# A change to a kernel

A Trainium2 kernel in Tile. Each change is traced through the code before it is run; then its result is given, and at the end why.

## The inputs

From the reference program:

~~~python
D_MODEL = 1024
BATCH = 1
SEQ = 256
DEPTH = 1
GRID_W = 64
CTX_LEN = 256
HEAD_DIM = 64
KV_HEADS = 2
A_HEADS = 8
B_HEADS = 8
GROUP = A_HEADS // KV_HEADS
Q_BLOCK = 128
WINDOW = 128
BAND = Q_BLOCK + 2 * WINDOW
ROPE_HALF = HEAD_DIM // 2
ROPE_THETA = 10000.0
N_EXPERTS = 32
TOP_K = 4
D_EXPERT = D_MODEL
SWIGLU_ALPHA = 1.702
SWIGLU_LIMIT = 7.0
RMS_EPS = 1e-6
ATTN_SCALE = HEAD_DIM ** -0.5
NEG_INF = -1e30
KV_W = KV_HEADS * HEAD_DIM
Q_A = A_HEADS * HEAD_DIM
Q_B = B_HEADS * HEAD_DIM
KV_COLS = 4 * KV_W
IN_COLS = KV_COLS + Q_A + Q_B + 2 * D_MODEL
kernel_name = 'hybrid_gated_gqa_window_moe_dit_block'
_drawn_inputs = setup_inputs
def setup_inputs(seed: int = 0) -> dict:
    key = jax.random.key(seed)
    ks = jax.random.split(key, 22)
    L, D = DEPTH, D_MODEL
    def nrm(k, shape, scale):
        return jax.random.normal(k, shape, jnp.float32) * scale
    return {
        'x': nrm(ks[0], (BATCH, SEQ, D), 1.0),
        'c': nrm(ks[1], (BATCH, D), 1.0),
        'ctx': nrm(ks[2], (BATCH, CTX_LEN, D), 1.0),
        'c_ctx': nrm(ks[3], (D,), 1.0),
        'w_mod': nrm(ks[4], (L, D, 6 * D), 0.5 * D ** -0.5),
        'b_mod': nrm(ks[5], (L, 6 * D), 0.01),
        'norm1_g': 1.0 + nrm(ks[6], (L, D), 0.02),
        'norm2_g': 1.0 + nrm(ks[7], (L, D), 0.02),
        'w_in': nrm(ks[8], (L, D, IN_COLS), D ** -0.5),
        'q_norm_g': 1.0 + nrm(ks[9], (L, HEAD_DIM), 0.02),
        'k_norm_g': 1.0 + nrm(ks[10], (L, HEAD_DIM), 0.02),
        'sink': nrm(ks[11], (L, B_HEADS), 0.5),
        'w_br_a': nrm(ks[12], (L, Q_A, D), Q_A ** -0.5),
        'w_br_b': nrm(ks[13], (L, Q_B, D), Q_B ** -0.5),
        'w_o': nrm(ks[14], (L, D, D), D ** -0.5),
        'w_router': nrm(ks[15], (L, D, N_EXPERTS), D ** -0.5),
        'b_router': nrm(ks[16], (L, N_EXPERTS), 0.01),
        'w_e1': nrm(ks[17], (L, N_EXPERTS, D, 2 * D_EXPERT), D ** -0.5),
        'b_e1': nrm(ks[18], (L, N_EXPERTS, 2 * D_EXPERT), 0.01),
        'w_e2': nrm(ks[19], (L, N_EXPERTS, D_EXPERT, D), D_EXPERT ** -0.5),
        'b_e2': nrm(ks[20], (L, N_EXPERTS, D), 0.01),
        'final_g': 1.0 + nrm(ks[21], (D,), 0.02),
    }
def setup_inputs(seed=0):
    import zlib
    import numpy as np
    out = dict(_drawn_inputs(seed))
    spreads = {}
    factors = {'ctx': 2.775,
     'b_mod': 3.109,
     'norm1_g': 8.0,
     'norm2_g': 3.688,
     'q_norm_g': 8.0,
     'k_norm_g': 8.0,
     'sink': 8.0,
     'b_router': 4.85,
     'b_e1': 23.485,
     'b_e2': 64.0,
     'final_g': 7.346}
    for name, (base, spread) in spreads.items():
        noise = np.random.default_rng([zlib.crc32(name.encode()), seed]).standard_normal(out[name].shape)
        drawn = base * np.exp(spread * noise) if base else spread * noise
        out[name] = __import__('jax').numpy.asarray(drawn.astype(out[name].dtype))
    for name, factor in factors.items():
        out[name] = (out[name] * factor).astype(out[name].dtype)
    return out
~~~

## The kernel

This version passes the check below. Parts that the changes do not touch are left out, as marked.

~~~python
from contextlib import ExitStack
import concourse.bass as bass
import concourse.tile as tile
from concourse import mybir
from concourse._compat import with_exitstack
F32 = mybir.dt.float32
F32R = mybir.dt.float32r
BF16 = mybir.dt.bfloat16
I32 = mybir.dt.int32
AF = mybir.ActivationFunctionType
ALU = mybir.AluOpType
AX = mybir.AxisListType
# ... lines 13 to 21 left out
N_RING_A = 5
N_RING_B = 8
C_ID, C_IOTA, C_BD, C_BD2, C_TRI, C_COS, C_SIN, C_MK, C_END = 0, 128, 192, 320, 834, 322, 578, 962, 1218
C_KEEP = 192
V_CC, V_N1G, V_N2G, V_QG, V_BM, V_END = 0, 16, 24, 32, 36, 84
@with_exitstack
def tile_dit_block(ctx: ExitStack, tc: tile.TileContext, xcT, consts, small, rows,
                   w_mod, w_in, w_br, w_o, w_r, w1, b1, w2, b2, out):
    nc = tc.nc
    ctx.enter_context(tc.manual_schedule())
    per = ctx.enter_context(tc.tile_pool(name="per", bufs=1))
    ring_a = ctx.enter_context(tc.tile_pool(name="ring_a", bufs=N_RING_A))
    dram = ctx.enter_context(tc.tile_pool(name="dram", bufs=1, space=DRAM))
    late = ExitStack()
    pieces = []
    for i in range(8):
        pieces.append(("mod0", i, w_mod[i]))
    def ins(*ids):
        pieces.extend(("in", i, w_in[i]) for i in ids)
    def mods(*ids):
        pieces.extend(("mod", i, w_mod[8 + i]) for i in ids)
    ins(2, 6, 3, 7), mods(0), ins(4, 8), mods(1), ins(5, 9, 0, 1), mods(2), ins(10), mods(3), ins(11)
    mods(4, 5), ins(12)
    mods(6, 7, 8), ins(13), mods(9, 10, 11, 12)
    pieces.append(("br", 0, w_br[0]))
    mods(13)
    pieces.append(("br", 1, w_br[1]))
    mods(14, 15)
    for i in range(2, 4):
        pieces.append(("br", i, w_br[i]))
    for i in range(4):
        pieces.append(("wo", i, w_o[i]))
    def w1s(e, ks):
        pieces.extend(("w1", (e, k), w1[e, k]) for k in ks)
    def w2s(e):
        pieces.extend(("w2", (e, k), w2[e, k]) for k in range(4))
    w1s(0, range(8))
    for e in range(NE - 2):
        w1s(e + 1, range(2))
        w2s(e)
        w1s(e + 1, range(2, 8))
# ... lines 63 to 82 stand in the diff
    def take(kind, idx):
        return held[kind, idx][0]
    def done(kind, idx):
# ... lines 86 to 109 stand in the diff
    keep = per.tile([128, C_KEEP], F32, name="keep")
    nc.sync.dma_start(out=keep, in_=consts[:, 0:C_KEEP])
    ident, iota = keep[:, C_ID:C_ID + 128], keep[:, C_IOTA:C_IOTA + 64]
    tanh = [per.tile([128, 4, 256], F32, name=f"tanh{i}", tag="t4", bufs=4) for i in range(4)]
    tmk = tanh[2].rearrange("p a b -> p (a b)")[:, 0:C_END - C_TRI]
    sinkb = f1.tile([128, 8], F32, name="sinkb")
    def const(c, n):
        return cst[:, c - C_KEEP:c - C_KEEP + n]
    bd, bd2 = const(C_BD, 128), const(C_BD2, 2)
    cos, sin = const(C_COS, 256), const(C_SIN, 256)
    ones = per.tile([128, 128], F32, name="ones")
    nc.vector.memset(ones, 1.0)
    ones_b = per.tile([128, 128], BF16, name="ones_b")
    nc.vector.memset(ones_b, 1.0)
    eps = per.tile([128, 1], F32, name="eps")
    nc.vector.memset(eps, EPS)
    tri = per.tile([128, 128], BF16, name="tri")
    id_b = f1.tile([128, 128], BF16, name="id_b")
    mk_b = f1.tile([128, 2, 128], BF16, name="mk_b")
    junk = per.tile([128, 1], F32, name="junk")
    cc = sm[:, V_CC:V_CC + 16].rearrange("p (k r) -> p k r", r=2)
    th = f1.tile([128, 8, 2], F32, name="th")
    nc.scalar.activation(out=th, in_=cc, func=AF.Tanh, scale=0.5)
    cmod = f1.tile([128, 8, 32], F32, name="cmod", tag="t1", bufs=5)
    nc.vector.memset(cmod, 0.0)
    nc.vector.scalar_tensor_tensor(out=th, in0=th, scalar=1.0, in1=cc, op0=ALU.add, op1=ALU.mult)
    nc.vector.tensor_scalar(out=cmod[:, :, 0:2], in0=th, scalar1=0.5, scalar2=None, op0=ALU.mult)
    ssp = ps1.tile([128, 512], F32, name="ssp", tag="y")
    for k in range(8):
        sq = f1.tile([128, 256], F32, name="sq", tag="t1", bufs=5)
        v = xn[0][:, k, :]
# ... lines 141 to 145 left out
    def inv_norm(ps):
        r = f1.tile([128, 256], F32, name="rinv", tag="t1", bufs=5)
        nc.scalar.activation(out=r, in_=ps, func=AF.Sqrt, bias=eps, scale=1.0 / 1024)
# ... lines 149 to 151 left out
    for k in range(8):
        v = xn[0][:, k, :]
        (nc.gpsimd if k >= 6 else nc.vector).tensor_tensor(out=v, in0=v, in1=rinv, op=ALU.mult)
    mod_ps = ps1.tile([128, 512], F32, name="mod", tag="tp", bufs=3)
    for k in range(8):
# ... lines 157 to 161 left out
        if k == 3:
            nc.sync.dma_start(out=cst, in_=consts[:, C_KEEP:C_TRI])
            nc.sync.dma_start(out=tmk, in_=consts[:, C_TRI:C_END])
            nc.sync.dma_start(out=sinkb, in_=rows[0:1, 0:8].to_broadcast([128, 8]))
        if k == 4:
            nc.sync.dma_start(out=xn[1], in_=xcT[1])
            for h in range(2):
# ... lines 169 to 172 left out
                nc.scalar.copy(out=crow[:, 512 * h:512 * h + 512], in_=cps)
    msb = per.tile([128, 512], F32, name="msb", tag="msb")
    nc.vector.tensor_copy(msb, mod_ps)
    mtp = ps1.tile([128, 4, 128], F32, name="mtp", tag="tp", bufs=3)
    for b in range(4):
        nc.tensor.transpose(mtp[:, b, :], msb[:, 128 * b:128 * b + 128], ident)
    mod0 = f1.tile([128, 2, 16], F32, name="mod0")
# ... lines 180 to 184 left out
    moda = per.tile([128, 32], F32, name="moda")
# ... lines 186 to 190 left out
    def mod_end(t):
        mod_left[t // 2] -= 1
        while mod_first[0] < 16 and not mod_left[mod_first[0]]:
# ... lines 194 to 200 left out
    def mod_p():
        t, w = mod_start()
        nc.gpsimd.tensor_tensor(out=w, in0=w, in1=crow, op=ALU.mult)
        mod_sum.append((t, w))
# ... lines 205 to 208 left out
    a1 = f1.tile([128, 2, 8], F32, name="a1")
# ... lines 210 to 212 left out
    h_hi = [hx_hi, f1.tile([128, 8, 256], F32R, name="hc_hi", tag="hc", bufs=2)]
    h_lo = [hx_lo, f1.tile([128, 8, 256], F32R, name="hc_lo", tag="hc", bufs=2)]
    def modulate(r, ks):
        for k in ks:
            v = xn[r][:, k, :]
            if r == 0:
# ... lines 219 to 222 left out
                nc.vector.tensor_tensor(out=h_lo[r][:, k, :], in0=v, in1=h_hi[r][:, k, :].bitcast(F32),
                                        op=ALU.subtract)
            else:
# ... lines 226 to 228 left out
                lo_pend.append(k)
    lo_pend = []
    def modulate_lo():
        while lo_pend:
            k = lo_pend.pop(0)
            nc.vector.scalar_tensor_tensor(out=h_lo[1][:, k, :], in0=xn[1][:, k, :], scalar=mod0[:, 1, k:k + 1],
                                           in1=h_hi[1][:, k, :].bitcast(F32), op0=ALU.add, op1=ALU.subtract)
    n_split = [0]
    def split(src, share):
        n = n_split[0]
        n_split[0] += 1
        hl = per.tile([128, 2048], F32R, name="whl", tag="whl", bufs=3)
        hi, lo = hl[:, 0:1024], hl[:, 1024:2048]
        nc.scalar.copy(out=hi, in_=src)
        (nc.vector if n % share == share - 1 else nc.gpsimd).tensor_tensor(out=lo, in0=src, in1=hi.bitcast(F32),
                                                               op=ALU.subtract)
        return hi, lo
    def mm3(ps, lt, rt, start, stop):
        nc.tensor.matmul(ps, lt[0], rt[0], start=start, stop=False)
        nc.tensor.matmul(ps, lt[0], rt[1], start=False, stop=False)
        nc.tensor.matmul(ps, lt[1], rt[0], start=False, stop=stop)
# ... lines 250 to 252 left out
    halves += [("br", i, b) for i, b in br_order] + [("wo", i, b) for i in range(4) for b in range(2)]
# ... lines 254 to 265 left out
    def proj(i, b, rs, ps=None, between=None, mid=None):
        w = weights("in", i, b, 8)
        if ps is None:
            n_proj[0] += 1
            if n_proj[0] % 2:
                ps = ps1.tile([128, 512], F32, name="mm", tag="mm")
            else:
                ps = ps1.tile([128, 512], F32, name="mm", tag="s", bufs=3)
        for r in rs:
            for k in range(8):
                mm3(ps[:, 256 * r:256 * r + 256], [t[:, k, :] for t in w],
                    (h_hi[r][:, k, :], h_lo[r][:, k, :]), k == 0, k == 7)
            if mid and r == rs[0]:
                mid()
        if between:
            between()
        after("in", i, b)
        return ps
    shuf = [(i + 16) % 32 for i in range(32)]
    vt = f1.tile([128, 4, 256], F32, name="vt")
    ssq = ps1.tile([128, 24], F32, name="ssq", tag="y")
    LO, HI = slice(0, 64), slice(64, 128)
    def rotate(dst, src, nm):
        c, s = rope[nm]
        sh = f1.tile([128, 256], F32, name="sh", tag="t1", bufs=5)
        nc.vector.stream_shuffle(out=sh, in_=src, mask=shuf)
        nc.vector.tensor_tensor(out=dst, in0=src, in1=c, op=ALU.mult)
        nc.vector.tensor_tensor(out=sh, in0=sh, in1=s, op=ALU.mult)
        nc.vector.tensor_tensor(out=dst, in0=dst, in1=sh, op=ALU.add)
    sq_pend = []
    def flush_sq():
        while sq_pend:
            c, sq = sq_pend.pop(0)
            for qt in range(2):
                nc.tensor.matmul(ssq[:, 8 * qt + 2 * c:8 * qt + 2 * c + 2], sq[:, 128 * qt:128 * qt + 128], bd2,
                                 start=True, stop=True)
    q_pend = []
# ... lines 303 to 312 stand in the diff
        if len(sq_pend) > 1:
            flush_sq()
        if c < 4:
            sq = f1.tile([128, 256], F32, name="sqq", tag="t1", bufs=5)
            nc.scalar.activation(out=sq, in_=ps[:, 0:256], func=AF.Square)
            sq_pend.append((c, sq))
        q = f1.tile([128, 256], F32, name="q", tag="t1", bufs=5)
        rotate(q, ps[:, 0:256], "q" if c < 4 else "b")
# ... lines 321 to 331 stand in the diff
    def scores(u, i):
# ... lines 333 to 343 stand in the diff
        st = f1.tile([128, 4], F32, name="st", tag="st", bufs=12)
        nc.vector.reduce_max(st[:, 0:1], ps, axis=AX.X)
        p = P_t[u][:, i, :]
        if br == 0:
            col = 2 * c + kv
            nc.vector.tensor_tensor(out=st[:, 1:2], in0=st[:, 0:1], in1=nrs[:, 8 * qt + col:8 * qt + col + 1], op=ALU.mult)
            nc.scalar.activation(out=p, in_=ps, func=AF.Exp, bias=st[:, 1:2],
                                 scale=rs[:, 8 * qt + col:8 * qt + col + 1], accum_out=st[:, 2:3])
        else:
            h = 4 * kv + c
            nc.vector.tensor_scalar(out=st[:, 1:2], in0=st[:, 0:1], scalar1=-0.125,
                                    scalar2=nsink[:, h:h + 1], op0=ALU.mult, op1=ALU.min)
            nc.scalar.activation(out=p, in_=ps, func=AF.Exp, bias=st[:, 1:2], scale=0.125,
                                 accum_out=st[:, 2:3])
            nc.scalar.activation(out=st[:, 3:4], in_=sinkb[:, h:h + 1], func=AF.Exp, bias=st[:, 1:2])
        norm_pend.append((u, st))
        st_t[u, i] = st
        norm_p(1)
    norm_pend = []
    st_t = {}
    def norm_p(left=0):
        while len(norm_pend) > left:
            u, st = norm_pend.pop(0)
            if u >= 4:
                nc.vector.tensor_tensor(out=st[:, 2:3], in0=st[:, 2:3], in1=st[:, 3:4], op=ALU.add)
            nc.vector.reciprocal(st[:, 2:3], st[:, 2:3])
    def turn(u, i):
        qt, kv = divmod(i, 2)
        if i == 0:
            PT_t[u] = f1.tile([128, 2, 4, 256], F32, name="PT", tag="hc", bufs=2)
        p = P_t[u][:, i, :]
# ... lines 375 to 377 left out
        dst = PT_t[u][:, kv, :, 128 * qt:128 * qt + 128]
        if i % 2:
            nc.vector.tensor_copy(dst, tp)
        else:
            nc.scalar.copy(out=dst, in_=tp)
    def weigh(u):
        br = u // 4
        y = ps1.tile([128, 512], F32, name="y", tag="y")
        for qt in range(2):
            for kv in range(2):
                nc.tensor.matmul(y[64 * kv:64 * kv + 64, 256 + 128 * qt:384 + 128 * qt],
                                 st_t.pop((u, 2 * qt + kv))[:, 2:3].to_broadcast([128, 64]), ident,
                                 start=True, stop=True)
        for kc in range(4):
            for kv in range(2):
                nc.tensor.matmul(y[64 * kv:64 * kv + 64, 0:256],
                                 vt[:, kc, 128 * br + 64 * kv:128 * br + 64 * kv + 64],
                                 PT_t[u][:, kv, kc, :], start=(kc == 0), stop=(kc == 3))
        r = f1.tile([128, 256], F32, name="r", tag="t1", bufs=5)
        y_pend.extend([
            lambda: nc.scalar.copy(out=r, in_=y[:, 256:512]),
            lambda: nc.vector.tensor_tensor(out=r, in0=y[:, 0:256], in1=r, op=ALU.mult),
            lambda: nc.scalar.copy(out=y_hi[:, u, :], in_=r),
            lambda: nc.vector.tensor_tensor(out=y_lo[:, u, :], in0=r, in1=y_hi[:, u, :].bitcast(F32),
                                            op=ALU.subtract)])
    y_pend = []
    def y_steps(n):
        for _ in range(min(n, len(y_pend))):
            y_pend.pop(0)()
    def gate(m):
        ps = proj(6 + m // 2, m % 2, (0,), between=q_store)
        nc.scalar.activation(out=tanh[m // 4][:, m % 4, :], in_=ps[:, 0:256], func=AF.Tanh, scale=0.5)
    prep(0)
    modulate(0, range(4))
    prep(1)
    modulate(0, range(4, 8))
    prep(2)
    rope = {"b": (cos, sin)}
    def rope_table(nm, col):
        tb = rope_t[nm]
        for j, t in enumerate((cos, sin)):
            nc.vector.tensor_scalar(out=tb[:, j, :], in0=t, scalar1=sm[:, V_QG + col + j:V_QG + col + j + 1],
                                    scalar2=None, op0=ALU.mult)
# ... lines 421 to 428 stand in the diff
            nc.vector.tensor_copy(tri, tmk[:, 0:128])
            nc.vector.tensor_scalar(out=nsink, in0=sinkb, scalar1=-1.0, scalar2=None, op0=ALU.mult)
            nc.vector.tensor_copy(id_b, ident)
            nc.vector.tensor_copy(mk_b, tmk[:, 128:384].rearrange("p (a b) -> p a b", a=2))
            rope_table("k", 2)
        if c in (1, 2):
            for i in (2 * c - 2, 2 * c - 1):
                nc.scalar.activation(out=csq[i], in_=xn[1][:, 2 * i:2 * i + 2, :].rearrange("p a b -> p (a b)"),
                                     func=AF.Square)
        elif c == 3:
            for i in (0, 2):
                nc.gpsimd.tensor_tensor(out=csq[i], in0=csq[i], in1=csq[i + 1], op=ALU.add)
        elif c == 4:
            nc.gpsimd.tensor_tensor(out=csq[0], in0=csq[0], in1=csq[2], op=ALU.add)
        elif c == 5:
            csp = ps1.tile([128, 512], F32, name="csp", tag="tp", bufs=3)
            for i in range(2):
                nc.tensor.matmul(csp[:, 0:256], ones, csq[0][:, 256 * i:256 * i + 256], start=(i == 0), stop=(i == 1))
            rinv_c = inv_norm(csp[:, 0:256])
        elif c > 5:
            modulate_lo()
            modulate(1, range(3 * c - 18, 3 * c - 15))
        if c < 6:
            gate(c)
            if 0 < c < 5:
                mod_v()
    flush_sq()
    gate(6)
    modulate_lo()
    modulate(1, (6, 7))
    gate(7)
    modulate_lo()
# ... lines 461 to 467 stand in the diff
        for t in range(4):
            nc.tensor.matmul(ssq[:, 16 + 2 * t:18 + 2 * t], k0[:, 128 * t:128 * t + 128], bd2, start=True, stop=True)
        nc.scalar.activation(out=rall, in_=ssq, func=AF.Sqrt, bias=eps, scale=1.0 / 64)
        nc.scalar.activation(out=junk, in_=eps, func=AF.Exp)
        nc.vector.reciprocal(rall, rall)
        nc.vector.tensor_copy(k2.rearrange("p (t d) -> p t d", t=8),
                              rall[:, 16:24].unsqueeze(2).to_broadcast([128, 8, 64]))
    kb = proj(0, 1, (0, 1), ps1.tile([128, 512], F32, name="kb", tag="s", bufs=3), mid=k_sums)
    mod_p()
    rotate(k1[:, 0:256], kb[:, 0:256], "b")
    nc.scalar.copy(out=k1[:, 256:512], in_=kb[:, 256:512])
    k_parts(1, k1)
    nrs = f1.tile([128, 16], F32, name="nrs")
    rs = f1.tile([128, 16], F32, name="rs")
    nc.vector.tensor_scalar(out=nrs, in0=rall[:, 0:16], scalar1=-0.125, scalar2=None, op0=ALU.mult)
    nc.vector.tensor_scalar(out=rs, in0=rall[:, 0:16], scalar1=0.125, scalar2=None, op0=ALU.mult)
    vps = [ps1.tile([128, 512], F32, name="vps", tag=("tp", "tp", "s", "mm")[t],
                    bufs=(3, 3, 3, 1)[t]) for t in range(4)]
    def v_half(b, mid):
        w = weights("in", 1, b, 4)
        for t in range(4):
            r, o = t // 2, 128 * (t % 2)
            for kk in range(4):
                k = 4 * b + kk
                mm3(vps[t][:, 0:256], (h_hi[r][:, k, o:o + 128], h_lo[r][:, k, o:o + 128]),
                    (w[0][:, kk, :], w[1][:, kk, :]), k == 0, k == 7)
            if t == 1:
                mid()
        after("in", 1, b)
    def k_norm():
        rkp = ps1.tile([128, 512], F32, name="rkp", tag="tp", bufs=3)
        for t in range(4):
            nc.tensor.matmul(rkp[:, 128 * t:128 * t + 128], k2[:, 128 * t:128 * t + 128], ident, start=True,
                             stop=True)
        nc.scalar.copy(out=k0, in_=rkp)
        nc.vector.tensor_tensor(out=k2, in0=ka, in1=k0, op=ALU.mult)
        rotate(k0[:, 0:256], k2[:, 0:256], "k")
        nc.scalar.activation(out=k0[:, 256:512], in_=k2[:, 256:512], func=AF.Copy,
                             scale=sm[:, V_QG + 2:V_QG + 3])
    gp = [None, None]
    def gate_half(m, n):
        i, b = 6 + m // 2, m % 2
        if n == 0:
            gp[0] = ps1.tile([128, 512], F32, name="mm", tag="mm")
            gp[1] = weights("in", i, b, 8)
        ps, w = gp
        for k in range(4 * n, 4 * n + 4):
            mm3(ps[:, 0:256], [t[:, k, :] for t in w], (h_hi[0][:, k, :], h_lo[0][:, k, :]), k == 0, k == 7)
        if n:
            nc.scalar.activation(out=tanh[m // 4][:, m % 4, :], in_=ps[:, 0:256], func=AF.Tanh, scale=0.5)
# ... lines 518 to 523 stand in the diff
        if t % 2:
            nc.scalar.copy(out=vt[:, t, :], in_=vps[t][:, 0:256])
        else:
            nc.vector.tensor_copy(vt[:, t, :], vps[t][:, 0:256])
    mod_p()
    for i in range(4):
        scores(0, i)
        if i in (1, 2):
            gate_half(8, i - 1)
        if i == 1:
            mod_v()
            mod_a()
    mod_v()
    mod_a()
    g2_dram = dram.tile([1, 1024], F32, name="g2_dram")
    def br_prod(br, m, w, ps, d):
        mm = m % 2
        for k in range(4):
            mm3(ps[:, 0:256], [v[:, k, 128 * mm:128 * mm + 128] for v in w],
                (y_hi[:, 4 * br + k, :], y_lo[:, 4 * br + k, :]), k == 0, k == 3)
        g = 8 * br + m
        nc.vector.scalar_tensor_tensor(out=d, in0=tanh[g // 4][:, g % 4, :], scalar=1.0,
                                       in1=ps[:, 0:256], op0=ALU.add, op1=ALU.mult)
    for u in range(8):
        for i in range(4):
            y_steps((1, 0, 1, 2)[i])
            turn(u, i)
            if u < 7:
                scores(u + 1, i)
            else:
                norm_p()
            if u and i == 1:
                weigh(u - 1)
            if i < 2 and u < 7:
                gate_half(9 + u, i)
            elif i > 1 and u == 7:
                if i == 2:
                    d0 = per.tile([128, 512], F32, name="d0", tag="msb")
                    w = weights("br", 0, 0, 4)
                ps = ps1.tile([128, 512], F32, name="mm", tag="mm")
                br_prod(0, i - 2, w, ps, d0[:, 256 * i - 512:256 * i - 256])
                if i == 3:
                    after("br", 0, 0)
            if i == 0:
                mod_p()
                if u % 2:
                    mod_v()
            elif i == 1:
                mod_v()
                if u == 6:
# ... lines 574 to 589 stand in the diff
    nc.scalar.dma_start(out=wr, in_=w_r)
    brb = moe.tile([128, 32], F32, name="brb")
    nc.scalar.dma_start(out=brb, in_=rows[0:1, 32:64].to_broadcast([128, 32]))
    pump()
    be1 = moe.tile([128, 512], F32, name="be1")
    nc.scalar.dma_start(out=be1, in_=b1)
    m_hi = moe.tile([128, 8, 256], F32R, name="m_hi", tag="m8", bufs=2)
    m_lo = moe.tile([128, 8, 256], F32R, name="m_lo", tag="m8", bufs=2)
    br_out = {0: [d0[:, 0:256], d0[:, 256:512]]}
    def merge(i, br):
        w = weights("br", i, br, 4)
        for mm in range(2):
            ps = ps2.tile([128, 512], F32, name="br", tag=("xg", "sp")[mm], bufs=2)
            d = moe.tile([128, 256], F32, name="mt", tag="TT" if (i, br) == (1, 0) else "mt",
                         bufs=2 if (i, br) == (1, 0) else 4)
            br_prod(br, 2 * i + mm, w, ps, d)
            br_out.setdefault(i, []).append(d)
        after("br", i, br)
        if br:
            t = br_out.pop(i)
            for mm in range(2):
                m = 2 * i + mm
                nc.vector.tensor_tensor(out=t[mm], in0=t[mm], in1=t[2 + mm], op=ALU.add)
                nc.scalar.copy(out=m_hi[:, m, :], in_=t[mm])
                nc.vector.tensor_tensor(out=m_lo[:, m, :], in0=t[mm], in1=m_hi[:, m, :].bitcast(F32),
                                        op=ALU.subtract)
    merge(1, 0)
    modb = moe.tile([128, 32], F32, name="modb")
# ... lines 618 to 621 left out
    g2t = moe.tile([8, 128], F32, name="g2t", tag="SW", bufs=1)
    nc.vector.tensor_copy(g2t, gp2[0:8, 0:128])
    nc.gpsimd.dma_start(out=g2_dram.rearrange("o (b p) -> (o b) p", b=8), in_=g2t)
    g1h = moe.tile([128, 8], F32, name="g1h")
    nc.vector.tensor_scalar(out=g1h, in0=modb[:, 0:8], scalar1=0.5, scalar2=None, op0=ALU.mult)
    sh2 = modb[:, 8:16]
    a2 = moe.tile([128, 8], F32, name="a2")
    nc.vector.scalar_tensor_tensor(out=a2, in0=modb[:, 16:24], scalar=1.0, in1=sm[:, V_N2G:V_N2G + 8],
                                   op0=ALU.add, op1=ALU.mult)
    for i, br in br_order[3:]:
        merge(i, br)
    z = per.tile([128, 2, 1024], F32, name="z", tag="y8", bufs=2)
    acc = per.tile([128, 2, 1024], F32, name="acc", tag="y8", bufs=2)
    rl = ps2.tile([128, 512], F32, name="rl", tag="y")
    rt = moe.tile([128, 2], F32, name="rt")
    mask = moe.tile([128, 2, 32], F32, name="mask")
    mask_b = moe.tile([128, 2, 32], BF16, name="mask_b")
    comb = moe.tile([128, 2, 32], F32, name="comb")
    rankm = moe.tile([128, 2, 32], F32, name="rankm")
    lb = moe.tile([128, 32], F32, name="lb")
    def stats(m, zt, sq):
        tp = ps2.tile([128, 4, 128], F32, name="tz", tag="tp")
        for tb in range(2):
            s = slice(128 * tb, 128 * tb + 128)
            nc.tensor.matmul(rl[:, 64 + tb:65 + tb], sq[:, s], ones[:, 0:1], start=(m == 0 and tb == 0),
                             stop=(m == 7), skip_group_check=True)
            nc.tensor.matmul(rl[:, 32 * tb:32 * tb + 32], zt[:, s], wr[:, m, :], start=False, stop=(m == 7),
                             skip_group_check=True)
        for tb in range(2):
            nc.tensor.transpose(tp[:, tb, :], zt[:, 128 * tb:128 * tb + 128], ident)
        nc.scalar.copy(out=z[:, :, 128 * m:128 * m + 128], in_=tp[:, 0:2, :])
    def bias1(e):
        u = ps2.tile([128, 2, 512], F32, name="u", tag="u")
        for ch in range(4):
            c0 = 64 * (ch // 2)
            nc.tensor.matmul(u[c0:c0 + 64, ch % 2, :], ident[:, 4 * e + ch:4 * e + ch + 1].to_broadcast([128, 64]),
                             be1, start=True, stop=False)
        return u
    pend = None
    for m in range(8):
        w = weights("wo", m // 2, m % 2, 8)
        ps = ps2.tile([128, 512], F32, name="o", tag="xg", bufs=2)
        for k in range(8):
# ... lines 665 to 671 stand in the diff
        sq = moe.tile([128, 256], F32, name="sq2", tag="mt", bufs=4)
        nc.scalar.activation(out=sq, in_=x1T[:, m, :], func=AF.Square)
        zt = moe.tile([128, 256], F32, name="zt", tag="mt", bufs=4)
        nc.vector.tensor_scalar(out=zt, in0=x1T[:, m, :], scalar1=a2[:, m:m + 1], scalar2=None, op0=ALU.mult)
        if pend:
            stats(*pend)
        pend = (m, zt, sq)
        if m == 1:
            lp = ps2.tile([128, 512], F32, name="lp", tag="sp", bufs=2)
            for k in range(8):
                nc.tensor.matmul(lp[:, 0:32], sh2[:, k:k + 1].to_broadcast([128, 128]), wr[:, k, :],
                                 start=(k == 0), stop=(k == 7))
            nc.vector.tensor_tensor(out=lb, in0=lp[:, 0:32], in1=brb, op=ALU.add)
    stats(*pend)
# ... lines 686 to 692 stand in the diff
    nc.gpsimd.dma_start(out=be2, in_=b2)
    nc.gpsimd.dma_start(out=fg, in_=rows[0:1, 1024:2048].to_broadcast([128, 1024]))
    nc.scalar.activation(out=rt, in_=rl[:, 64:66], func=AF.Sqrt, bias=eps, scale=1.0 / 1024)
    nc.scalar.activation(out=junk, in_=eps, func=AF.Exp)
    u0 = bias1(0)
    def x1_back(tb):
        for h in range(2):
            tp = ps2.tile([128, 4, 128], F32, name="tx", tag="sp", bufs=2)
            for b in range(4):
                nc.tensor.transpose(tp[:, b, :], x1T[:, 4 * h + b, 128 * tb:128 * tb + 128], ident)
            nc.scalar.copy(out=acc[:, tb, 512 * h:512 * h + 512], in_=tp.rearrange("p a b -> p (a b)"))
    x1_back(0)
    nc.vector.reciprocal(rt, rt)
    lg = moe.tile([128, 2, 40], F32, name="lg")
    rp = moe.tile([128, 2, 40], F32, name="rp")
    m8 = moe.tile([128, 2, 8], F32, name="top8")
    nm = moe.tile([128, 2, 2], F32, name="nm")
    nc.gpsimd.memset(lg[:, :, 32:40], LOW)
    for tb in range(2):
        nc.vector.scalar_tensor_tensor(out=lg[:, tb, 0:32], in0=rl[:, 32 * tb:32 * tb + 32],
                                       scalar=rt[:, tb:tb + 1], in1=lb, op0=ALU.mult, op1=ALU.add)
    for tb in range(2):
        nc.vector.max(out=m8[:, tb, :], in_=lg[:, tb, 0:32])
    nc.vector.tensor_scalar(out=nm[:, :, 0], in0=m8[:, :, 0], scalar1=-1.0, scalar2=None, op0=ALU.mult)
    nc.vector.memset(m8[:, :, 4:8], LOW)
    for tb in range(2):
        nc.vector.match_replace(out=rp[:, tb, :], in_to_replace=m8[:, tb, :], in_values=lg[:, tb, :], imm_value=-LOW)
# ... lines 720 to 729 left out
    spare.append(x1)
    pump()
# ... lines 732 to 734 left out
    def pick(p):
        S = moe.tile([128, 2, 128], F32, name="S", tag="S", bufs=2)
# ... lines 737 to 747 left out
    cmax = moe.tile([128, 1], F32, name="cmax")
    cint = moe.tile([128, 1], I32, name="cint")
    nc.vector.reduce_max(cmax, cp, axis=AX.X)
    nc.vector.tensor_copy(cint, cmax)
    def gather(p):
        S = SS.pop(p)
        XT[p] = per.tile([128, 8, 128], F32, name="XT", tag="t4", bufs=4)
# ... lines 755 to 764 left out
    def spread(p, es):
        sw = moe.tile([128, 2, 128], F32, name="SW", tag="SW", bufs=1)
        for tb in range(2):
            for j, e in enumerate(es):
# ... lines 769 to 774 left out
        TT[p] = moe.tile([128, 2, 128], F32, name="TT", tag="TT", bufs=2)
        nc.scalar.copy(out=TT[p], in_=tp[:, 0:2, :])
# ... lines 777 to 800 left out
    def act_turn(e, aT=None):
# ... lines 802 to 807 left out
        nc.scalar.copy(out=aT, in_=tp)
        return aT
    def gemm2(e, aT, between=None):
        p, j = divmod(e, 2)
        y = ps2.tile([128, 512], F32, name="y", tag="y")
        if j == 0 and e < NE - 2:
            YY[p] = per.tile([128, 1024], F32, name="YY", tag="t4", bufs=4)
# ... lines 815 to 824 left out
        if e >= NE - 2:
            YY[e] = per.tile([128, 512], F32, name="YL", tag="t4", bufs=4)
# ... lines 827 to 847 left out
    def settle():
        ctp = ps2.tile([128, 512], F32, name="ctp", tag="tp")
        combT = moe.tile([32, 256], F32, name="combT")
# ... lines 851 to 853 left out
        for tb in range(2):
            for h in range(2):
# ... lines 856 to 858 left out
                t = per.tile([128, 512], F32, name="bt", tag="msb")
# ... lines 860 to 889 left out
        gemm2(e, aT)
        gemm1(e + 1, u, range(2, 8), steps(e + 1))
        act(e + 1, u)
    e0, e1 = NE - 2, NE - 1
    aT = []
    scatter(NE // 2 - 2, (0,))
    u = bias1(e1)
    gemm1(e1, u, (0,))
    aT0 = act_turn(e0)
    gemm1(e1, u, (1,))
    scatter(NE // 2 - 2, (1,))
    gemm1(e1, u, range(2, 8), steps(e1))
    act(e1, u)
    g2x = per.tile([128, 512], F32, name="g2x", tag="msb")
    for h in range(2):
        nc.vector.tensor_copy(g2x[64 * h:64 * h + 64, :], g2[64 * h:64 * h + 64, 512 * h:512 * h + 512])
    gemm2(e0, aT0, {2: lambda: aT.append(act_turn(e1, per.tile([128, 4, 128], F32, name="aTL", tag="t4", bufs=4)))})
    gemm2(e1, aT[0], {0: lambda: scatter_one(e0, 0), 1: lambda: scatter_one(e0, 1)})
    cnt = nc.values_load(cint[0:1, 0:1], min_val=0, max_val=256)
    with tc.If(cnt > CAP):
        over = moe.tile([128, 2, 32], F32, name="over")
        od = dram.tile([2, 32, 128], F32, name="od")
        for tb in range(2):
            nc.vector.tensor_scalar(out=over[:, tb, :], in0=rankm[:, tb, :], scalar1=float(CAP), scalar2=None,
                                    op0=ALU.is_ge)
# ... lines 915 to 923 stand in the diff
                                    op0=ALU.mult)
            for k in range(8):
                tp = ps2.tile([128, 4, 128], F32, name="th", tag="tp")
                nc.tensor.transpose(tp[:, 0, :], z[:, tb, 128 * k:128 * k + 128], ident)
                nc.vector.tensor_scalar(out=h2T[:, k, 128 * tb:128 * tb + 128], in0=tp[:, 0, :],
                                        scalar1=sh2[:, k:k + 1], scalar2=None, op0=ALU.add)
        def body(e):
            ws = []
            for k in range(8):
                w = ring("b")
                nc.sync.dma_start(out=w, in_=w1[bass.ds(e, 1), k].rearrange("e p n -> (e p) n"))
                ws.append(w)
            vs = []
            for k in range(4):
                w = ring("a")
                nc.sync.dma_start(out=w, in_=w2[bass.ds(e, 1), k].rearrange("e p n -> (e p) n"))
                vs.append(w.rearrange("p (k c) -> p k c", k=2))
            cv = moe.tile([128, 2], F32, name="cv")
            for tb in range(2):
                nc.sync.dma_start(out=cv[:, tb:tb + 1], in_=od[tb][bass.ds(e, 1)].rearrange("e t -> t e"))
            bb = ring("a")
            bsrc = b1.rearrange("(e c) n -> e (c n)", c=4)
            nc.sync.dma_start(out=bb, in_=bsrc[bass.ds(e, 1)].to_broadcast([128, 2048]))
            for tb in range(2):
                aT = per.tile([128, 8, 128], F32, name="ATd", tag="t4", bufs=4)
                for ch in range(4):
                    u = ps2.tile([128, 512], F32, name="ud", tag="xg", bufs=2)
                    for k in range(8):
                        nc.tensor.matmul(u, h2T[:, k, 128 * tb:128 * tb + 128], ws[k][:, 512 * ch:512 * ch + 512],
                                         start=(k == 0), stop=(k == 7))
                    t = tmp4
                    ub, a = t[:, 0, :], t[:, 1, :]
                    nc.vector.tensor_tensor(out=ub, in0=u, in1=bb[:, 512 * ch:512 * ch + 512], op=ALU.add)
                    nc.vector.tensor_scalar(out=ub[:, 0:256], in0=ub[:, 0:256], scalar1=LIMIT, scalar2=None,
                                            op0=ALU.min)
                    nc.scalar.activation(out=a[:, 0:256], in_=ub[:, 0:256], func=AF.Sigmoid, scale=ALPHA)
                    nc.vector.tensor_scalar(out=ub[:, 256:512], in0=ub[:, 256:512], scalar1=LIMIT, scalar2=-LIMIT,
                                            op0=ALU.min, op1=ALU.max)
                    nc.vector.tensor_tensor(out=a[:, 0:256], in0=a[:, 0:256], in1=ub[:, 0:256], op=ALU.mult)
                    nc.vector.scalar_tensor_tensor(out=a[:, 256:512], in0=ub[:, 256:512], scalar=1.0,
                                                   in1=a[:, 0:256], op0=ALU.add, op1=ALU.mult)
                    tp = ps2.tile([128, 4, 128], F32, name="td", tag="tp")
                    for b in range(2):
                        nc.tensor.transpose(tp[:, b, :], a[:, 256 + 128 * b:384 + 128 * b], ident)
                    nc.scalar.copy(out=aT[:, 2 * ch:2 * ch + 2, :], in_=tp[:, 0:2, :])
                for h in range(2):
                    s = slice(512 * h, 512 * h + 512)
                    y = ps2.tile([128, 512], F32, name="yd", tag="sp", bufs=2)
                    for k in range(8):
                        nc.tensor.matmul(y, aT[:, k, :], vs[k // 2][:, k % 2, s], start=(k == 0), stop=(k == 7))
                    t = per.tile([128, 512], F32, name="bt", tag="msb")
# ... lines 975 to 980 left out
    fin = moe.tile([128, 2, 4], F32, name="fin")
    for tb in range(2):
        scatter_one(e1, tb)
        sq = per.tile([128, 1024], F32, name="sqf", tag="t4", bufs=4)
# ... lines 985 to 989 left out
    for tb in range(2):
        res = per.tile([128, 1024], F32, name="res", tag="t4", bufs=4)
# ... lines 992 to 998 left out
    late.close()
def _constants():
# ... lines 1001 to 1006 left out
    c[:, C_TRI:C_TRI + 128] = i[:, None] < i[None, :]
    c[:, C_IOTA:C_IOTA + 64] = np.arange(64)[None, :]
    inv = np.float32(10000.0) ** (-(np.arange(16, dtype=np.float32) * np.float32(2.0) / np.float32(32)))
# ... lines 1010 to 1018 left out
def _pack(a):
# ... lines 1020 to 1038 left out
    pair = lambda w: np.ascontiguousarray(
        w.reshape(w.shape[:-2] + (w.shape[-2] // 256, 2, 128, w.shape[-1])).swapaxes(-3, -2)
    ).reshape(w.shape[:-2] + (w.shape[-2] // 256, 128, 2 * w.shape[-1]))
# ... lines 1042 to 1066 left out
def kernel(**inputs):
# ... lines 1068 to 1071 left out
    args = [nc.dram_tensor(n, arrays[n].shape, F32, kind="ExternalInput").ap() for n in _ORDER]
    args.append(nc.dram_tensor("out", (256, 1024), F32, kind="ExternalOutput").ap())
# ... lines 1074 to 1077 left out
~~~

## The check

Each version is built for the chip and then run in the instruction-level simulator with its race detector on. The run must end, and the outputs must be finite and agree with the reference within bounds. A version can fail by a data race, a semaphore race, a deadlock, NaN or inf, wrong values, a read of memory that it has not written, or a refusal by the build. The simulator fills memory that was never written with NaN and refuses most reads of bytes that still belong to an earlier tile. Tile gives a tile its slot at its first write; tiles of one tag take their slots in the order in which the code first writes them, while other ready work may be reordered; a deadlock over slots is found when the kernel is built.

## Change 1, to the kernel above

~~~diff
--- before.py
+++ after.py
@@ -63,20 +63,19 @@
     w1s(NE - 1, range(8))
     w2s(NE - 2)
     w2s(NE - 1)
-    state = {"next": 0, "a": N_RING_A, "b": 0, "ring_b": None}
+    state = {"next": 0, "a": N_RING_A}
     spare = []
     n_done = [0]
     held = {}
     def pump():
-        while state["next"] < len(pieces) and (state["a"] or state["b"] or spare):
+        while state["next"] < len(pieces) and (state["a"] or spare):
             kind, idx, src = pieces[state["next"]]
-            which = "a" if state["a"] else "b" if state["b"] else "c"
-            if which == "c":
+            which = "a" if state["a"] else "b"
+            if which == "b":
                 t = spare.pop(0)
             else:
-                pool = ring_a if which == "a" else state["ring_b"]
-                t = pool.tile([128, 2048], F32, name="ring_" + which, tag="ring_" + which)
-                state[which] -= 1
+                t = ring_a.tile([128, 2048], F32, name="ring_a", tag="ring_a")
+                state["a"] -= 1
             nc.sync.dma_start(out=t, in_=src)
             held[kind, idx] = (t, which)
             state["next"] += 1
@@ -86,24 +85,30 @@
         n_done[0] += 1
         assert pieces[n_done[0] - 1][:2] == (kind, idx), (pieces[n_done[0] - 1][:2], kind, idx)
         t, which = held.pop((kind, idx))
-        if which == "c":
+        if which == "b":
             spare.append(t)
         else:
-            state[which] += 1
+            state["a"] += 1
+        pump()
+    def big(i, dtype=F32, shape=(128, 2048), name="ring_b"):
+        return per.tile(list(shape), dtype, name=name, tag=f"big{i}")
+    def grow(*ids):
+        spare.extend(big(i) for i in ids)
         pump()
     fr = ExitStack()
     f1 = fr.enter_context(tc.tile_pool(name="f1", bufs=1))
     ps1 = fr.enter_context(tc.tile_pool(name="ps1", bufs=1, space=PSUM))
-    hx_hi = f1.tile([128, 8, 256], F32R, name="hx_hi")
-    hx_lo = f1.tile([128, 8, 256], F32R, name="hx_lo")
-    Q = f1.tile([128, 8, 2, 256], F32R, name="Q")
-    K = f1.tile([128, 2, 2, 2, 512], F32R, name="K")
-    rope_t = {n: f1.tile([128, 2, 256], F32, name="rope_" + n) for n in "qk"}
-    cst = f1.tile([128, C_TRI - C_KEEP], F32, name="cst")
+    hx_hi = big(5, F32R, (128, 8, 256), "hx_hi")
+    hx_lo = big(6, F32R, (128, 8, 256), "hx_lo")
+    Q = [big(1 + 2 * i, F32R, (128, 4, 2, 256), "Q") for i in range(2)]
+    K = [big(2 + 2 * i, F32R, (128, 2, 2, 512), "K") for i in range(2)]
+    tabs = big(0, name="tabs")
+    cst = tabs[:, 0:C_TRI - C_KEEP]
+    rope_t = {n: tabs[:, 1024 + 512 * i:1536 + 512 * i].rearrange("p (j c) -> p j c", j=2) for i, n in enumerate("qk")}
     crow = f1.tile([128, 1024], F32, name="crow")
     sm = per.tile([128, V_END], F32, name="sm")
     nc.scalar.dma_start(out=sm, in_=small)
-    xn = [f1.tile([128, 8, 256], F32, name="xn", tag="p", bufs=2) for _ in range(2)]
+    xn = [per.tile([128, 8, 256], F32, name="xn", tag="bigp", bufs=2) for _ in range(2)]
     for i in range(2):
         nc.sync.dma_start(out=xn[0][:, 4 * i:4 * i + 4, :], in_=xcT[0][:, 4 * i:4 * i + 4, :])
     pump()
@@ -303,10 +308,10 @@
     def q_store():
         while q_pend:
             c, q = q_pend.pop(0)
-            nc.scalar.copy(out=Q[LO, c, 0, :], in_=q[LO])
-            nc.scalar.copy(out=Q[HI, c, 1, :], in_=q[HI])
-            nc.vector.tensor_tensor(out=Q[HI, c, 0, :], in0=q[LO], in1=Q[LO, c, 0, :].bitcast(F32), op=ALU.subtract)
-            nc.vector.tensor_tensor(out=Q[LO, c, 1, :], in0=q[HI], in1=Q[HI, c, 1, :].bitcast(F32), op=ALU.subtract)
+            nc.scalar.copy(out=Q[c // 4][LO, c % 4, 0, :], in_=q[LO])
+            nc.scalar.copy(out=Q[c // 4][HI, c % 4, 1, :], in_=q[HI])
+            nc.vector.tensor_tensor(out=Q[c // 4][HI, c % 4, 0, :], in0=q[LO], in1=Q[c // 4][LO, c % 4, 0, :].bitcast(F32), op=ALU.subtract)
+            nc.vector.tensor_tensor(out=Q[c // 4][LO, c % 4, 1, :], in0=q[HI], in1=Q[c // 4][HI, c % 4, 1, :].bitcast(F32), op=ALU.subtract)
     def q_chunk(c):
         i, b = 2 + c // 2, c % 2
         ps = proj(i, b, (0,), between=q_store)
@@ -321,11 +326,11 @@
         q_pend.append((c, q))
     def k_parts(br, k):
         for kv, own, other in ((0, LO, HI), (1, HI, LO)):
-            nc.scalar.copy(out=K[own, br, kv, 0, :], in_=k[own])
-            nc.vector.tensor_copy(K[other, br, kv, 0, :], k[own])
-            nc.vector.tensor_tensor(out=K[own, br, kv, 1, :], in0=k[own],
-                                    in1=K[own, br, kv, 0, :].bitcast(F32), op=ALU.subtract)
-            nc.vector.tensor_copy(K[other, br, kv, 1, :], K[own, br, kv, 1, :].bitcast(F32))
+            nc.scalar.copy(out=K[br][own, kv, 0, :], in_=k[own])
+            nc.vector.tensor_copy(K[br][other, kv, 0, :], k[own])
+            nc.vector.tensor_tensor(out=K[br][own, kv, 1, :], in0=k[own],
+                                    in1=K[br][own, kv, 0, :].bitcast(F32), op=ALU.subtract)
+            nc.vector.tensor_copy(K[br][other, kv, 1, :], K[br][own, kv, 1, :].bitcast(F32))
     y_hi = per.tile([128, 8, 256], F32R, name="y_hi", tag="y8", bufs=2)
     y_lo = per.tile([128, 8, 256], F32R, name="y_lo", tag="y8", bufs=2)
     P_t, PT_t = {}, {}
@@ -333,11 +338,11 @@
         qt, kv = divmod(i, 2)
         br, c = divmod(u, 4)
         if i == 0:
-            P_t[u] = f1.tile([128, 4, 512], F32, name="P", tag="p", bufs=2)
+            P_t[u] = per.tile([128, 4, 512], F32, name="P", tag="bigp", bufs=2)
         ps = ps1.tile([128, 512], F32, name="s", tag="s", bufs=3)
-        q = Q[:, u, kv, 128 * qt:128 * qt + 128]
-        nc.tensor.matmul(ps, q, K[:, br, kv, 0, :], start=True, stop=False)
-        nc.tensor.matmul(ps, q, K[:, br, kv, 1, :], start=False, stop=(br == 0))
+        q = Q[br][:, c, kv, 128 * qt:128 * qt + 128]
+        nc.tensor.matmul(ps, q, K[br][:, kv, 0, :], start=True, stop=False)
+        nc.tensor.matmul(ps, q, K[br][:, kv, 1, :], start=False, stop=(br == 0))
         if br:
             o = 128 * (1 - qt)
             nc.tensor.matmul(ps[:, o:o + 128], id_b, mk_b[:, qt, :], start=False, stop=True)
@@ -421,8 +426,8 @@
         rope[nm] = (tb[:, 0, :], tb[:, 1, :])
     rope_table("q", 0)
     nsink = f1.tile([128, 8], F32, name="nsink")
-    csq = [f1.tile([128, 512], F32, name="csq", tag="t2", bufs=3) for _ in range(3)]
-    csq.append(per.tile([128, 512], F32, name="csq", tag="msb"))
+    csq = [f1.tile([128, 512], F32, name="csq", tag="t2", bufs=2) for _ in range(2)]
+    csq += [tanh[3].rearrange("p a b -> p (a b)")[:, 512 * i:512 * i + 512] for i in range(2)]
     for c in range(8):
         q_chunk(c)
         if c == 0:
@@ -461,7 +466,8 @@
     ka = proj(0, 0, (0, 1), ps1.tile([128, 512], F32, name="ka", tag="s", bufs=3), between=q_store)
     mod_v()
     mod_v()
-    k0, k1, k2 = (f1.tile([128, 512], F32, name="kt", tag="t2", bufs=3) for _ in range(3))
+    k0, k2 = (f1.tile([128, 512], F32, name="kt", tag="t2", bufs=2) for _ in range(2))
+    k1 = tabs[:, 1024:1536]
     nc.scalar.activation(out=k0, in_=ka, func=AF.Square)
     rall = f1.tile([128, 24], F32, name="rall")
     def k_sums():
@@ -518,6 +524,7 @@
             after("in", i, b)
     v_half(0, k_norm)
     k_parts(0, k0)
+    grow(0)
     mod_v()
     v_half(1, lambda: None)
     for t in (3, 2, 1, 0):
@@ -574,16 +581,20 @@
                     mod_v()
             elif i == 3:
                 mod_a()
+        if u == 2:
+            grow(1, 2)
+        elif u == 6:
+            grow(3, 4, 5, 6)
+            spare.append(per.tile([128, 2048], F32, name="ring_b", tag="bigp", bufs=2))
+            pump()
     y_steps(4)
     weigh(7)
     y_steps(4)
     nc.scalar.activation(out=junk, in_=eps, func=AF.Sqrt)
     fr.close()
-    ring_b = late.enter_context(tc.tile_pool(name="ring_b", bufs=N_RING_B, reuse_waits="tile"))
-    state["ring_b"], state["b"] = ring_b, N_RING_B
     moe = late.enter_context(tc.tile_pool(name="moe", bufs=1, reuse_waits="tile"))
     ps2 = late.enter_context(tc.tile_pool(name="ps2", bufs=1, space=PSUM, reuse_waits="tile"))
-    x1 = moe.tile([128, 2048], F32, name="x1")
+    x1 = per.tile([128, 2048], F32, name="x1", tag="bigp", bufs=2)
     x1T = x1.rearrange("p (k c) -> p k c", k=8)
     nc.scalar.dma_start(out=x1T, in_=xcT[0])
     wr = moe.tile([128, 8, 32], F32, name="wr")
@@ -665,7 +676,7 @@
             mm3(ps[:, 0:256], [v[:, k, :] for v in w], (m_hi[:, k, :], m_lo[:, k, :]), k == 0, k == 7)
         after("wo", m // 2, m % 2)
         if m == 5:
-            spare.append(per.tile([128, 2048], F32, name="ring_c", tag="whl", bufs=3))
+            spare.append(per.tile([128, 2048], F32, name="ring_b", tag="whl", bufs=3))
             pump()
         nc.vector.scalar_tensor_tensor(out=x1T[:, m, :], in0=ps[:, 0:256], scalar=g1h[:, m:m + 1],
                                        in1=x1T[:, m, :], op0=ALU.mult, op1=ALU.add)
@@ -686,7 +697,7 @@
     gf = per.tile([128, 2048], F32, name="gf", tag="whl", bufs=3)
     g2, fg = gf[:, 0:1024], gf[:, 1024:2048]
     tmp4 = per.tile([128, 4, 512], F32, name="tmp", tag="whl", bufs=3)
-    spare.extend([moe.tile([128, 2048], F32, name="ring_c", tag="m8", bufs=2) for _ in range(2)])
+    spare.extend([moe.tile([128, 2048], F32, name="ring_b", tag="m8", bufs=2) for _ in range(2)])
     pump()
     nc.gpsimd.dma_start(out=g2, in_=g2_dram[0:1, :].to_broadcast([128, 1024]))
     be2 = moe.tile([32, 1024], F32, name="be2")
@@ -915,9 +926,12 @@
         nc.vector.tensor_tensor(out=over, in0=over, in1=comb, op=ALU.mult)
         for tb in range(2):
             nc.sync.dma_start(out=od[tb].rearrange("e t -> t e"), in_=over[:, tb, :])
+        turn_b = [0]
         def ring(w):
-            n = "ring_" + w
-            return (ring_a if w == "a" else ring_b).tile([128, 2048], F32, name=n, tag=n)
+            if w == "a":
+                return ring_a.tile([128, 2048], F32, name="ring_a", tag="ring_a")
+            turn_b[0] += 1
+            return big(turn_b[0] % 7)
         h2T = x1T
         for tb in range(2):
             nc.vector.tensor_scalar(out=z[:, tb, :], in0=z[:, tb, :], scalar1=rt[:, tb:tb + 1], scalar2=None,
~~~

### Trace

1. The hunks in order.
- `state`/`pump`/`done`: the `ring_b` pool and its counter go. A slot is either "a" (`ring_a`, 5 bufs) or "b" (a tile popped from `spare`).
- `big(i)`: a `per` tile with tag `big{i}`; no bufs is given, so the pool's `bufs=1` holds. `grow` appends such tiles to `spare` and pumps.
- `hx_hi`, `hx_lo`, `Q`, `K`, `cst` and `rope_t` move into big5, big6, big1/3, big2/4 and big0. `xn` moves to tag `bigp`, bufs 2.
- `q_store`, `k_parts`, `scores`: indices follow the split of Q and K; P takes `bigp`.
- `csq`: two `t2` tiles plus two views of `tanh[3]`. `kt`: two `t2` tiles, and `k1` in `tabs`.
- `grow(0)` follows `k_parts(0, k0)`; `grow(1, 2)` follows u=2; `grow(3, 4, 5, 6)` and a `bigp` tile follow u=6.
- The `ring_b` pool is removed, `x1` takes `bigp`, and two spares are renamed.
- Overflow branch: `ring("b")` returns `big(turn_b[0] % 7)`.

2. Shapes. Each big slot is 2048 x 4 = 8 KiB. `Q` half: 4*2*256 = 2048 elements. `K` half: 2*2*512 = 2048. `hx`: 8*256 = 2048. `tabs`: `cst` is 834-192 = 642 columns at 0:642, rope q at 1024:1536, rope k at 1536:2048. No overlap inside `tabs`.

3. Space. The first phase moves 16+16+16+4+2.5+16 = 70.5 KiB out of `f1`, drops a 2 KiB `t2` buffer, and adds 7*8+16 = 72 KiB to `per`. The later phase loses 64 KiB of `ring_b` and 8 KiB of `x1`, against the same 72 KiB. Growth is nil.

4. Do the Q and K indices match? Before: `Q[:, u, kv, ...]`, u in 0..7. Now `Q[br][:, c, kv, ...]` with `br, c = divmod(u, 4)`; u=5 gives `Q[1]`, c=1, and `q_store` for c=5 writes `Q[5 // 4][.., 5 % 4, ..]`. Same data. `K[br][own, kv, 0, :]` keeps partition first. Engines and dtypes do not change.

5. Is `csq` in `tanh[3]` clobbered? The four views are summed for c=3 and 4, and `csq[0]` is read for c=5. `tanh[3]` receives gates 12 to 15, written by `gate_half(9 + u)` from u=3 on. `tmk` lies in `tanh[2]`. The accesses do not meet.

6. Does `k1` over rope q destroy a table in use? `rotate(q, ..., "q" if c < 4 else "b")` ends with chunk 3, long before `rotate(k1[:, 0:256], kb[:, 0:256], "b")`. That rotate reads `cos`/`sin` in columns 130:642, away from 1024:1536. Closed.

7. Is `tabs` read after `grow(0)`? `bd2` is last printed in `k_sums`, rope k in `k_norm` (run inside `v_half(0, k_norm)`), and `k1` in `k_parts(1, k1)`; all three come first. After it, `scores` reads `id_b`, `mk_b`, `nsink` and `sinkb`, which are separate `f1` tiles. `bd` has no printed reader; left-out lines are not guessed at.

8. `grow(1, 2)` at the end of u=2: the inner loop has run `scores(3, 0..3)`, the last use of `Q[0]` and `K[0]` since br=0 ends at u=3. `grow(3, 4, 5, 6)` at the end of u=6: `scores(7, 0..3)` is done, and `gate_half(15, 0)` and `gate_half(15, 1)` were the last reads of `hx_hi`/`hx_lo`. Each release hangs on earlier instructions, so the sync queue can only wait for work already issued.

9. Tag `bigp`: xn0, xn1, P0..P7, a ring tile, x1. The ring tile needs P6's slot, and `turn(6, 0..3)` ran in u=6. `pump` fills it at once, because `spare` is drained while pieces remain. `x1` follows and needs P7's slot; `turn(7, 3)` precedes its DMA. The write order is kept.

10. Streaming count: 5 "a" slots, then 7 big and one `bigp` = 8 more by u=6, equal to the old `N_RING_B = 8`. A returned "b" tile is the same tile object written again, so its readers order the next DMA. Nothing found there.

11. Overflow branch. The loop in `body(e)` is `for k in range(8): w = ring("b")`, then `nc.sync.dma_start(out=w, ...)` and `ws.append(w)`. By hand: `turn_b` 1 gives big1, 2 gives big2, 3 big3, 4 big4, 5 big5, 6 big6, 7 gives 7 % 7 = big0, 8 gives 8 % 7 = big1. So `ws[0]` and `ws[7]` are two different tiles of tag `big1`, which has one slot.

12. Can `ws[0]` be released before `ws[7]` is first written? The readers of `ws[0]` are `nc.tensor.matmul(u, h2T[...], ws[k][:, 512 * ch:512 * ch + 512], ...)` at k=0, for ch 0..3 and both tb. They stand after the whole load loop. Each accumulation also needs `ws[7]` for k=7, and ch=1 reads `ws[0]` again after ch=0 has read `ws[7]`. So `ws[7]`'s DMA waits for a release that follows matmuls which themselves follow or need `ws[7]`. No order resolves this with one slot. The old ring had 8 bufs, enough for these eight tiles.

13. Does the runtime branch hide it? `with tc.If(cnt > CAP)` decides execution, yet its body is traced and given slots when the kernel is built, whatever `cnt` is. The "a" side is four `vs` plus `bb`, 5 tiles in 5 bufs, and it fits.

14. Weighing. The streamed phases close on the printed lines. The overflow body needs eight live tiles from seven single-slot tags, a slot cycle certain on every schedule and met at the build. A silent handover of big1 would instead show as a refused stale read, which is less likely. The forecast is a deadlock found when the kernel is built.

Verdict before the run: it deadlocks (chance of passing: 6 in 100).

### Result

The version deadlocked.

~~~text
DeadlockException: Deadlock detected!
Tile ring_b_6423 (needed by I-6424, InstDMACopy from kernel.py::948) is waiting for a slot of tag 'big1' of pool 'per' (bufs=1); all of that tag's slots are held by ring_b_6409.
If the tiles on a line above must be live at the same time, raise bufs= for their tag or give some of them another tag.
  line 1088, in kernel: with tile.TileContext(nc) as tc:
~~~

## Trying a fix

Steps 11 and 12 found this fault: `ring_b_6409` is `ws[0]`, `ring_b_6423` is `ws[7]`, and tag `big1` has `bufs=1`. A repair can supply an eighth slot; `m8` holds only spare ring tiles by then, whereas `bigp` also holds the live `x1`.

~~~diff
--- before.py
+++ after.py
@@ -932,5 +932,8 @@
                 return ring_a.tile([128, 2048], F32, name="ring_a", tag="ring_a")
             turn_b[0] += 1
-            return big(turn_b[0] % 7)
+            n = turn_b[0] % 8
+            if n == 7:
+                return moe.tile([128, 2048], F32, name="ring_b", tag="m8", bufs=2)
+            return big(n)
         h2T = x1T
         for tb in range(2):
~~~

Calls 1 to 6 take `big1` to `big6`, call 7 takes `m8`, call 8 takes `big0`: eight live tiles in eight slots, and each body call repeats that cycle. The printed `m8` tiles are 8 KiB each, so space does not grow, and the streamed pieces are consumed before the branch. A left-out user of `m8` or a later slot wait hidden by the first is possible, though unlikely. Chance of passing: 84 in 100.

The patched version passed the check.

The run confirms that the build finds a slot for all eight tiles and that the check passes; it was not run on a chip, nor does the run show whether the overflow branch was taken. The patch cures the fault for the check and keeps the change whole. It gives up nothing printed: it borrows an idle `m8` slot in that branch. No other printed place needs mending. That the streamed pieces are consumed before the branch rests partly on left-out lines.

## Why change 1 failed

The deciding rule comes from the tag's `bufs` and from the builder's report: tiles that must live together under one tag need as many slots, and a slot is taken at a tile's first write. Before the change, the pool `ring_b` with `N_RING_B = 8` gave the eight loads of `body` a slot each.

On a chip. The build stops while the instructions are being ordered, so no program exists and nothing reaches a chip.

The trace in hindsight. Steps 11, 12 and 13 decided it, and they hold: the wrap to a tag still in use, the release that cannot come first, and the `If` body that gets its slots at the build. Step 3 stands on recount: 70.5 KiB moved and 2 KiB dropped against 72 KiB added.

Step 7 rests partly on left-out lines for `bd`. The patched version keeps the streaming layout of steps 4 to 10, so the check passed with it; the failing build itself shows nothing about values there.

To carry over. When a ring pool is replaced by single-slot tags, count the tiles that must be live together at every user of the old ring, including a branch that is rarely taken. An index taken modulo the number of tags must not wrap within that count.
